# A change to a kernel

A Trainium2 kernel in raw Bass for eight cores. Each change is traced through the code before it is run; then its result is given, and at the end why.

## The inputs

From the reference program:

~~~python
D_MODEL = 2048
BATCH = 8
SEQ = 2048
DEPTH = 1
CHUNK = 64
N_META = 16
E_CONV = D_MODEL // 2
E_SSM = D_MODEL // 2
CONV_WIDTH = 31
SSM_GROUP = 16
SSM_STATE = 64
N_SSM_GROUPS = E_SSM // SSM_GROUP
NORM_EPS = 1e-6
LN_EPS = 1e-5
DT_MIN = 1e-3
DT_MAX = 1e-1
IN_SPLITS = (E_CONV, E_CONV, E_CONV, E_SSM, E_SSM, D_MODEL, D_MODEL)
IN_WIDTH = sum(IN_SPLITS)
kernel_name = "gated_conformer_s5_hybrid_block"
def setup_inputs(seed: int = 0) -> dict:
    key = jax.random.key(seed)
    ks = jax.random.split(key, 24)
    f32 = jnp.float32
    nrm = lambda k, shape, scale: jax.random.normal(k, shape, f32) * scale
    n_idx = jnp.arange(SSM_STATE, dtype=f32)
    lam_re = -0.5 + 0.01 * jax.random.normal(ks[10], (N_SSM_GROUPS, SSM_STATE), f32)
    lam_im = math.pi * n_idx[None, :] + 0.01 * jax.random.normal(ks[11], (N_SSM_GROUPS, SSM_STATE), f32)
    log_step = jax.random.uniform(ks[12], (N_SSM_GROUPS,), f32,
                                  math.log(DT_MIN), math.log(DT_MAX))
    return {
        "x": nrm(ks[0], (BATCH, SEQ, D_MODEL), 1.0),
        "meta": nrm(ks[1], (N_META, D_MODEL), 1.0),
        "norm_g": 1.0 + nrm(ks[2], (D_MODEL,), 0.01),
        "w_in": nrm(ks[3], (D_MODEL, IN_WIDTH), D_MODEL ** -0.5),
        "b_gate": nrm(ks[4], (2 * D_MODEL,), 0.01),
        "dw_w": nrm(ks[5], (CONV_WIDTH, 1, E_CONV), CONV_WIDTH ** -0.5),
        "dw_b": nrm(ks[6], (E_CONV,), 0.01),
        "ln_g": 1.0 + nrm(ks[7], (E_CONV,), 0.01),
        "ln_b": nrm(ks[8], (E_CONV,), 0.01),
        "w_conv": nrm(ks[9], (E_CONV, D_MODEL), E_CONV ** -0.5),
        "lam_re": lam_re,
        "lam_im": lam_im,
        "log_step": log_step,
        "b_re": nrm(ks[13], (N_SSM_GROUPS, SSM_STATE, SSM_GROUP), (2 * SSM_GROUP) ** -0.5),
        "b_im": nrm(ks[14], (N_SSM_GROUPS, SSM_STATE, SSM_GROUP), (2 * SSM_GROUP) ** -0.5),
        "c_re": nrm(ks[15], (N_SSM_GROUPS, SSM_GROUP, SSM_STATE), (2 * SSM_STATE) ** -0.5),
        "c_im": nrm(ks[16], (N_SSM_GROUPS, SSM_GROUP, SSM_STATE), (2 * SSM_STATE) ** -0.5),
        "d_skip": nrm(ks[17], (E_SSM,), 1.0),
        "w_glu": nrm(ks[18], (E_SSM, E_SSM), E_SSM ** -0.5),
        "b_glu": nrm(ks[19], (E_SSM,), 0.01),
        "w_ssm": nrm(ks[20], (E_SSM, D_MODEL), E_SSM ** -0.5),
        "w_out": nrm(ks[21], (D_MODEL, D_MODEL), D_MODEL ** -0.5),
        "final_g": 1.0 + nrm(ks[22], (D_MODEL,), 0.01),
    }
~~~

## The kernel

This version passes the check below. Parts that the changes do not touch are left out, as marked.

~~~python
import math
from contextlib import ExitStack
import numpy as np
import concourse.bass as bass
import concourse.mybir as mybir
from concourse.bass_utils import run_bass_kernel_spmd
F32 = mybir.dt.float32
BF16 = mybir.dt.bfloat16
I32 = mybir.dt.int32
AF = mybir.ActivationFunctionType
ALU = mybir.AluOpType
D = 2048
# ... lines 13 to 16 left out
NORM_EPS = 1e-6
# ... lines 18 to 27 left out
XM0 = CONST0 + 15360
US0 = XM0 + 66048
D0 = US0 + 32768
PR_LRE, PR_LIM, PR_STP, PR_D16, PR_LNG, PR_LNB, PR_BGLU, PR_BG = 0, 64, 128, 192, 256, 264, 272, 280
PRW = 312
class Count:
# ... lines 34 to 36 left out
    def next(self, *events):
        self.n += self.by
        for ev in events:
            if self.counted:
                assert self.value[ev] == self.n, ev
            else:
                assert ev not in self.value, ev
                self.value[ev] = self.n
        return self.sem, self.by
    def at(self, ev):
        if self.counted:
            return self.sem, self.value[ev]
        return self.sem, self.value.get(ev, 0)
    def last(self):
        return self.sem, self.n
    def end(self):
        return self.sem, max(self.value.values(), default=0)
# ... lines 54 to 62 left out
    def wait_ge(self, sem, v):
        if v > self.had.get(id(sem), 0):
            self.had[id(sem)] = v
            self.e.wait_ge(sem, v)
# ... lines 67 to 70 left out
ORDER = list(range(6, 16)) + list(range(6))
# ... lines 72 to 74 left out
ZBRANCH = [(i, i + 1) for i in range(8, 16, 2)]
ZUNITS = [(0, p) for p in [(6, 7)] + ZGATES + ZBRANCH] + [(1, p) for p in [(6, 7)] + ZBRANCH + ZGATES]
# ... lines 77 to 83 stand in the diff
def project_steps():
    yield "norm", 0
# ... lines 86 to 93 left out
    def some(kind, left, n=1):
        for _ in range(n):
# ... lines 96 to 134 left out
        for _ in range(n):
# ... lines 136 to 222 left out
    left = conv_fill()
    def fill(n):
        for _ in range(n):
# ... lines 226 to 286 left out
def merge_steps():
# ... lines 288 to 290 left out
    for i, (kind, j) in enumerate(MERGES):
        if i + 3 < 32:
            yield "pf", i + 3
        if i in (0, 8):
            for blk in ("11", "12", "22", "21"):
                yield "tb", 1 - i // 8, blk
# ... lines 297 to 339 stand in the diff
def steps():
    yield from project_steps()
# ... lines 342 to 347 left out
def build():
    nc = bass.Bass("TRN2", target_bir_lowering=False)
    def din(name, shape):
        return nc.dram_tensor(name, list(shape), F32, kind="ExternalInput").ap()
# ... lines 352 to 366 left out
    wtc_d = din("wtc", [128, 128, 48])
    out = nc.dram_tensor("out", [SEQ, D], F32, kind="ExternalOutput").ap()
# ... lines 369 to 376 stand in the diff
    with es:
        counts = []
# ... lines 379 to 382 left out
        def landed(name, n=None):
            if n is None:
                return count(name, 16)
            return [count(f"{name}{i}", 16) for i in range(n)]
        esz = {F32: 4, I32: 4, BF16: 2}
        nt = [0]
        def sb(name, shape, dt, off):
            nb = esz[dt]
            for s_ in shape[1:]:
                nb *= s_
            assert off % 32 == 0 and off >= BASE and off + nb <= TOP, (name, off, nb)
            nt[0] += 1
            h = nc.alloc_sbuf_tensor_at(f"{name}_{nt[0]}", list(shape), dt, offset=off)
            return h[tuple(slice(None) for _ in shape)]
# ... lines 397 to 407 left out
        ps = [ps2[j // 2][:, (j % 2) * 512:(j % 2 + 1) * 512] for j in range(8)]
        IDP = const("idp", [128, 240], BF16)
        NSG = const("nsg", [128, 1], F32)
        IOTOFF = coff[0]
# ... lines 412 to 428 left out
        SSQ = const("ssq", [128, 18], F32)
        RST = const("rst", [128, 18], F32)
        SQ4 = const("sq4", [128, 5], F32)
# ... lines 432 to 436 left out
        XM = sb("xm", [128, 4, 16, 512], BF16, XM0)
        XMM = sb("xmm", [128, 16, 16], BF16, XM0 + 65536)
        U = sb("u", [128, 64, 2, 8, 16], BF16, US0)
        YS = sb("ys", [128, 8, 2048], BF16, US0)
# ... lines 441 to 449 left out
        SMP = sb("smp", [128, 16, 64], F32, D0 + 94208)
# ... lines 451 to 481 left out
        MP = sb("mp", [128, 4, 8, 16], F32, D0 + 65792)
# ... lines 483 to 488 left out
        VM = [sb("vm0", [128, 512], BF16, IOTOFF), sb("vm1", [128, 512], BF16, LWOFF + 4096)]
# ... lines 490 to 503 left out
        YC = sb("yc", [128, 8, 2048], BF16, D0)
        YCS = [sb(f"ycs{i}", [128, 1024], BF16, D0 + 90112 + 2048 * i) for i in range(2)]
        ZS = sb("zs", [128, 3, 8, 128], BF16, D0 + 32768)
        ZT = {n: sb("zt", [128, 8, 512], BF16, D0 + 40960 + 8192 * i) for i, n in enumerate(("t4", "t2", "t1"))}
        ZW = [sb(f"zw{i}", [128, 2, 16, 128], BF16, D0 + 65536 + 8192 * i) for i in range(3)]
        ZO = {n: sb(f"zo{n}", [128, 512], BF16, D0 + 94208 + 1024 * i) for i, n in enumerate(ZOUT)}
        ZA = [sb(f"za{i}", [128, 512], F32, LWOFF + 5120 * i) for i in range(2)]
# ... lines 511 to 536 stand in the diff
        pool_made = count("pool_made")
        prm_in, g1r_in, dwb_in, wgl_in, fg_in = [landed(n) for n in ("prm_in", "g1r_in", "dwb_in", "wgl_in", "fg_in")]
        xt_in, wu_in, wr_in = landed("xt_in", 3), landed("wu_in", 8), landed("wr_in", 4)
        gst_out, ug_in, bct_in, tt_in = landed("gst_out", 2), landed("ug_in", 2), landed("bct_in", 4), landed("tt_in", 2)
        ys_in, wb_in, cast_out = landed("ys_in", 4), landed("wb_in", 4), landed("cast_out", 8)
        wtc_in, ag_in, zr_in, ycs_in = landed("wtc_in", 2), landed("ag_in", 2), landed("zr_in", 6), landed("ycs_in", 2)
        zw_in, zo_out = landed("zw_in", 3), dict(zip(ZOUT, landed("zo_out", 4)))
        gr_in, mv_in = landed("gr_in", 4), landed("mv_in", 4)
# ... lines 545 to 552 stand in the diff
                return tile_done.sem, 0
            if tile in act_read.value:
                return act_read.at(tile)
# ... lines 556 to 560 left out
        def quarters(bk):
            return [(slice(32 * q, 32 * q + 16), ps[bk][32 * q:32 * q + 16, 0:128]) for q in range(4)]
        def av(nb, j):
            return A[:, nb * 64:(nb + 1) * 64, j, :]
        def lwv(i, q):
# ... lines 566 to 588 stand in the diff
            left = {1: lambda k: raw[:, 0, k], 2: lambda k: raw[:, 0, k + 8], 3: lambda k: ZS[:, 2, k],
# ... lines 590 to 595 left out
        def z_place(u, n):
            half, tiles = ZUNITS[u]
            r, b = ZOUT[n]
            return tiles[r], 2 * half + b
        def tensor_prog(e):
# ... lines 601 to 647 left out
            for kind, *a in steps():
# ... lines 649 to 854 left out
                elif kind == "zp":
                    u, n = a
                    half = ZUNITS[u][0]
# ... lines 858 to 864 left out
                    left, right = z_product(u, n)
# ... lines 866 to 868 left out
                elif kind in ("ms", "mc"):
# ... lines 870 to 876 left out
                    if i in (0, 16):
                        w.wait_ge(*dve_made.at(("zm", ZUNITS.index((1, (14, 15) if i else (6, 7))), 4)))
                    chan_mm(bk, MV[i % 4], ys_cols if kind == "ms" else yc_cols, n, 8).then_inc(
# ... lines 880 to 904 stand in the diff
            zn = 0
            w.wait_ge(*tile_done.at(("gain", 1)))
            e.copy(out=GF[:, 0:1024], in_=ps2[0]).then_inc(*act_read.next(("gain", 0), ("gain", 1)))
            for kind, *a in steps():
                if kind == "norm":
# ... lines 910 to 915 left out
                    e.activation(out=XS[i % 2][0:n, :], in_=XT[i % 3][0:n, :], func=AF.Square, accum_out=q).then_inc(
# ... lines 917 to 1124 left out
                elif kind == "zp":
# ... lines 1126 to 1136 left out
                    i, blk = z_place(u, n)
# ... lines 1138 to 1144 left out
                    if i < 16:
                        e.activation(out=ZO[n], in_=ps[bank["zp", u, n]], func=AF.Silu).then_inc(*act_read.next(("zp", u, n)))
                    else:
                        e.activation(out=ZO[n], in_=ps[bank["zp", u, n]], func=AF.Tanh, bias=BGH[:, i - 16:i - 15],
                                     scale=0.5).then_inc(*act_read.next(("zp", u, n)))
                elif kind == "op":
# ... lines 1151 to 1216 stand in the diff
            def step_done():
                return dve_made.next(("par", dve_made.n))
            w.wait_ge(*pool_made.at("io0"))
            e.tensor_scalar(out=IDP, in0=io0, scalar1=0.0, scalar2=None, op0=ALU.is_equal).then_inc(*dve_made.next("ident"))
            e.memset(ON1, 1.0).then_inc(*dve_made.next("ones"))
            w.wait_ge(*pool_made.at("v32"))
# ... lines 1223 to 1247 left out
            for kind, *a in steps():
# ... lines 1249 to 1259 left out
                elif kind == "trans":
# ... lines 1261 to 1264 left out
                    if t == "m":
                        dst, src = XMM, pT[:, 0:256].rearrange("p (k t) -> p k t", k=16)
                    else:
                        dst = XM[:, t // 4, 0:8, (t % 4) * 128:(t % 4 + 1) * 128]
# ... lines 1269 to 1628 left out
                elif kind == "zm":
                    u, n = a
                    i, blk = z_place(u, n)
                    if i >= 16:
                        continue
                    dst = (YS if i < 8 else YC)[:, i % 8, blk * 512:(blk + 1) * 512]
                    w.wait_ge(*act_read.at(("zp", u, n)))
                    e.tensor_tensor(out=dst, in0=dst, in1=ZO[n], op=ALU.mult).then_inc(*dve_made.next(("zm", u, n)))
                elif kind in ("ms", "mc"):
# ... lines 1638 to 1654 stand in the diff
                    k = slice(4 * h, 4 * h + 4)
                    t11, t12, t22, t21 = [TB[b][:, k] for b in ("11", "12", "22", "21")]
                    for blk in {"t1": ("11", "12"), "t3": ("22",), "t2": (), "t4": ("21",)}[name]:
                        w.wait_ge(*tb_in[blk].at(c))
                    if name in ("t2", "t4"):
                        w.wait_ge(*dve_made.at(("tw", c, "t1" if name == "t2" else "t2", h)))
                    out_, p, q = {"t1": (t11, t12, t11), "t3": (t12, t22, t12), "t2": (t22, t22, t11),
# ... lines 1662 to 1712 stand in the diff
                    elif n == 7:
                        half(h22, h22).then_inc(*dve_made.next(("o22", u)))
# ... lines 1715 to 1768 stand in the diff
                return e.iota(ap, pattern, base=base, channel_multiplier=cm, allow_small_or_imprecise_dtypes=True)
            e.memset(UM, 0.0).then_inc(*pool_made.next("um0"))
            iota(io0, [[1, 240]], 0, -1).then_inc(*pool_made.next("io0"))
# ... lines 1772 to 1780 left out
            iota(v32.bitcast(I32), [[0, 1]], 0, 1).then_inc(*pool_made.next("v32"))
# ... lines 1782 to 1786 left out
            for kind, *a in steps():
# ... lines 1788 to 1875 left out
                elif kind == "pf":
# ... lines 1877 to 1881 left out
                        w.wait_ge(*tile_done.at(("zp", max(u for u in range(NZ) if u % 3 == 1), 4)))
# ... lines 1883 to 1906 stand in the diff
                if SEQ17[i] == "m":
                    return e.dma_start(out=XT[i % 3][0:16, :], in_=meta)
                return e.dma_start(out=XT[i % 3], in_=x_t[SEQ17[i]])
# ... lines 1910 to 1915 left out
            for kind, *a in steps():
# ... lines 1917 to 1951 left out
                elif kind == "zm":
                    u, n = a
                    i, blk = z_place(u, n)
# ... lines 1955 to 1979 left out
                elif kind == "tb":
                    c, blk = a
# ... lines 1982 to 1984 left out
                    else:
                        name = {b: t for t, b in TPLACE.items()}[blk]
                        w.wait_ge(*wt_out[name].at(0))
                        if name in ("t1", "t2"):
                            w.wait_ge(*dve_made.at(("tw", 1, "t4", 1)))
                    w.wait_ge(*cast_out[2 * n + h].at(0))
                    e.dma_start(out=TB[blk], in_=wo_b[n][:, 8 * h:8 * h + 8, :]).then_inc(*tb_in[blk].next(c))
                elif kind == "tw":
                    c, name, h = a
# ... lines 1994 to 2002 stand in the diff
                    else:
                        n, h = 2 * c + int(blk[1]) - 1, int(blk[0]) - 1
                        w.wait_ge(*cast_out[2 * n + h].at(0))
                        src = wo_b[n][:, 8 * h:8 * h + 8, :]
                    e.dma_start(out=W7[c][blk], in_=src).then_inc(*w7_in[c][blk].next(0))
# ... lines 2008 to 2070 stand in the diff
            prog(Counting())
        for c in counts:
            c.counted, c.n = True, 0
        with nc.allow_non_contiguous_dma(reason="small parameter layouts"):
            with nc.Block() as block:
                @block.sync
                def _(e):
                    sync_prog(e)
                @block.tensor
                def _(e):
                    tensor_prog(e)
                @block.scalar
                def _(e):
                    scalar_prog(e)
                @block.vector
                def _(e):
                    vector_prog(e)
                @block.gpsimd
                def _(e):
# ... lines 2090 to 2145 left out
~~~

## The check

Each version is built for the chip and then run in the instruction-level simulator with its race detector on. The run must end, and the outputs must be finite and agree with the reference within bounds. A version can fail by a data race, a semaphore race, a deadlock, NaN or inf, wrong values, a read of memory that it has not written, or a refusal by the build. The simulator fills memory that was never written with NaN and refuses most reads of bytes that still belong to an earlier tile.

## Change 1, to the kernel above

~~~diff
--- before.py
+++ after.py
@@ -77,7 +77,8 @@
 NZ = len(ZUNITS)
 ZLAST = NZ // 2 - 1
 ZOUT = {2: (0, 0), 3: (0, 1), 7: (1, 1), 4: (1, 0)}
-NU = 16
+UNITS = [(0, 0), (1, 0), (0, 1), (1, 1)] + [(q, c) for q in range(2, 8) for c in range(2)]
+NU = len(UNITS)
 TSUMS = ("t1", "t3", "t2", "t4")
 TPLACE = {"t1": "11", "t3": "12", "t2": "22", "t4": "21"}
 CASTS = [("o", n, h) for n in range(4) for h in range(2)]
@@ -297,43 +298,38 @@
         if i == 17:
             for blk in ("11", "21", "22"):
                 yield "w7", 0, blk
-            yield "x5", 0
-        for n in range(4):
+            yield "x5", 0, 0
+        if i == 31:
+            yield "x5", 0, 1
+        for n in (range(4) if i < 31 else (2, 3, 0, 1)):
             yield "m" + kind, j, n
             if i in sums and n in (1, 3):
                 yield ("tw",) + sums[i] + (n // 2,)
-            if i == 31 and n == 1:
-                yield "s12", 0
-    yield from (("s4", 0), ("s3", 0), ("x5", 1), ("x5", 2))
-    for blk in ("11", "21", "t2", "t1"):
+            if n == 3 and kind == "c":
+                yield "msp", j
+    yield from (("s12", 0), ("s4", 0), ("s3", 0), ("x5", 1, 0), ("x5", 1, 1))
+    for blk in ("11", "21", "t2", "t1", "22", "t3", "t4"):
         yield "w7", 1, blk
 def out_steps():
     yield ("fg",)
-    for u in range(NU):
+    for u, (q, c) in enumerate(UNITS):
+        ahead = UNITS[u + 1][0] if u + 1 < NU and UNITS[u + 1][1] == 0 else None
+        last = UNITS[u - 1] if u > 0 else (0, 0)
         for n in (1, 2, 6, 5, 3, 7, 4):
             yield "op", u, n
-            if n == 5 and u + 1 < 8:
-                yield "s12", u + 1
-            if n == 3 and u + 1 < 8:
-                yield "s4", u + 1
-            if n == 7 and u + 1 < 8:
-                yield "s3", u + 1
+            if n == 2 and last[1] == 1 and last[0] < 4:
+                yield "mld", last[0] + 4
             if n == 6 and u > 0:
                 yield "sq", u - 1
-            if n == 5 and 0 < u < 9:
-                yield "x5", u + 2
-                if u == 8:
-                    yield "x5", 11
-            if n == 5 and u >= 8:
-                yield "gin", u
-            if n == 3 and u > 8:
-                yield "fin", u - 1, 0
-                if u + 3 < NU:
-                    yield "x5", u + 3
-            if n == 4 and u > 8:
-                yield "fin", u - 1, 1
-            if n == 3 and 8 <= u + 1 and 9 <= u + 1 < NU:
-                yield "sin", u + 1
+            if ahead is not None and n in (5, 3, 7):
+                yield {5: "s12", 3: "s4", 7: "s3"}[n], ahead
+            if n == 3 and last[1] == 1:
+                yield "fin", last[0]
+                if last[0] + 2 < 8:
+                    for i in range(2):
+                        yield "x5", last[0] + 2, i
+            if n == 4 and u > 0 and last[1] == 0:
+                yield "part", u - 1
             if n == 3 and u == NU - 1:
                 yield ("gfg",)
     yield ("tail",)
@@ -369,8 +365,7 @@
     scr = nc.dram_tensor("gscr", [32, 128, 2048], BF16).ap()
     wo_b = nc.dram_tensor("wob", [4, 128, 16, 512], BF16).ap()
     wt_b = {n: nc.dram_tensor(f"w{n}b", [128, 8, 512], BF16).ap() for n in TSUMS}
-    s_b = nc.dram_tensor("sb", [7, 128, 3, 8, 128], BF16).ap()
-    h_b = nc.dram_tensor("hb", [8, 128, 2, 1024], F32).ap()
+    m_b = nc.dram_tensor("mb", [4, 128, 16, 256], BF16).ap()
     x_t = x.rearrange("(c t) d -> t c d", t=16)
     out_t = out.rearrange("(c t) d -> t c d", t=16)
     es = ExitStack()
@@ -511,26 +506,27 @@
         ZV = [sb(f"zv{i}", [128, 512], F32, LWOFF + 2048 + 5120 * i) for i in range(2)]
         GR = [sb(f"gr{i}", [128, 2048], BF16, D0 + 81920 + 4096 * i) for i in range(4)]
         MA = [sb(f"ma{i}", [128, 512], F32, D0 + 57344 + 2048 * i) for i in range(2)]
-        M = sb("m", [128, 16, 2048], BF16, XM0)
+        M = sb("m", [128, 8, 16, 256], BF16, XM0)
         MV = [sb(f"mv{i}", [128, 8, 128], BF16, D0 + 73728 + 2048 * i) for i in range(4)]
         def block(name, off, shape=(8, 512), dt=BF16):
             return sb(name, [128] + list(shape), dt, off)
-        us, ys = [US0 + 8192 * i for i in range(4)], [D0 + 8192 * i for i in range(4)]
+        us, ys, ms = [[o + 8192 * i for i in range(8)] for o in (US0, D0, XM0)]
         TB = {"11": block("tb", D0 + 32768), "12": block("tb", D0 + 40960), "22": block("tb", D0 + 49152),
               "21": block("tb", D0 + 65536)}
         W7 = [{"11": block("w", us[0]), "21": block("w", us[1]), "22": block("w", us[2])},
               {"11": block("w", ys[0]), "21": block("w", ys[1]), "t2": block("w", ys[2]), "t1": block("w", ys[3]),
-               "22": block("w", us[0]), "t3": block("w", us[1]), "t4": block("w", D0 + 49152)}]
+               "22": block("w", ms[4]), "t3": block("w", ms[5]), "t4": block("w", ms[6])}]
         for n in TSUMS:
             W7[0][n] = TB[TPLACE[n]]
+        MPR = [block("mp", ms[i], (16, 256)) for i in range(4)]
         FG = sb("fg", [128, 2048], F32, LWOFF)
         SQ2 = sb("sq2", [128, 16], F32, LWOFF + 8224)
-        HX = [block("hx", o, (2, 1024), F32) for o in (us[3], D0 + 81920, D0 + 90112, D0 + 40960)]
-        HG = [block("hg", o, (2, 1024), F32) for o in (D0 + 32768, us[2])]
-        SA = [block("sa", o, (2, 8, 128)) for o in (D0 + 61440, D0 + 65536)]
-        S4 = [block("s4", o, (8, 128)) for o in (D0 + 73728, D0 + 65536 + 4096)]
-        TT1, TU, TV = [block("tp", D0 + 75776 + 2048 * i, (512,), F32) for i in range(3)]
-        JK = [block("jk", D0 + 57344 + 2048 * i, (1024,)) for i in range(2)]
+        HX = [[block("hx", o, (2048,), F32) for o in (us[3], D0 + 81920)],
+              [block("hx", o, (2048,), F32) for o in (D0 + 73728, D0 + 90112)]]
+        SA = [block("sa", o, (2, 8, 128)) for o in (D0 + 61440, ms[7])]
+        S4 = [block("s4", o, (8, 128)) for o in (D0 + 57344, ms[7] + 4096)]
+        TU, TV = [block("tp", o, (512,), F32) for o in (D0 + 59392, ms[7] + 6144)]
+        JK = [block("jk", IOTOFF + 2048 * i, (1024,)) for i in range(2)]
         tile_done = count("tile_done")
         act_read, act_made = count("act_read"), count("act_made")
         dve_read, dve_made = count("dve_read"), count("dve_made")
@@ -545,8 +541,9 @@
         tb_in = dict(zip(TB, landed("tb_in", 4)))
         w7_in = [dict(zip(w, landed(f"w7_in{c}_", 7))) for c, w in enumerate(W7)]
         wt_out = dict(zip(TSUMS, landed("wt_out", 4)))
-        x5_in, h5_out, last_out = landed("x5_in", 4), landed("h5_out", 4), landed("last_out", 4)
-        s_out, s_in, hg_in, hg_out = landed("s_out"), landed("s_in", 2), landed("hg_in", 2), landed("hg_out", 2)
+        m_out, mp_in = landed("m_out"), landed("mp_in", 4)
+        x5_in, h5_out = [[landed(f"{n}{s_}_", 2) for s_ in range(2)] for n in ("x5_in", "h5_out")]
+        last_out = landed("last_out", 4)
         bank = {}
         def read_out(tile):
             if tile is None:
@@ -566,23 +563,16 @@
             return LW[:, i, :, 4 * q:4 * q + 4].rearrange("p t g -> p g t").unsqueeze(3).broadcast_to([128, 4, 8, 16])
         def bcv(i, q):
             return BCT[q % 4][:, :, i, :].unsqueeze(2).broadcast_to([128, 4, 8, 16])
-        def mt(k, t):
-            return M[:, k, t * 128:(t + 1) * 128]
-        def pair(u):
-            return u if u < 8 else 15 - u
-        def hx(u):
-            return u % 3 if u < 8 else (2, 0, 1, 3)[u % 4]
-        def sbuf(u):
-            return 0 if u < 8 else u % 2
-        def low(t):
-            return M[:, 0:8, t * 128:(t + 1) * 128]
-        def high(t):
-            return M[:, 8:16, t * 128:(t + 1) * 128]
+        def mrow(j, n):
+            return M[:, 2 * n:2 * n + 2, j, :]
+        def low(q, i):
+            return MPR[q % 4][:, 0:8, i * 128:(i + 1) * 128]
+        def high(q, i):
+            return MPR[q % 4][:, 8:16, i * 128:(i + 1) * 128]
         def o_product(u, n):
-            q, i = pair(u), sbuf(u)
-            left = {1: lambda k: mt(k, 2 * q), 2: lambda k: mt(k + 8, 2 * q), 3: lambda k: S4[i][:, k],
-                    4: lambda k: mt(k + 8, 2 * q + 1), 5: lambda k: SA[i][:, 0, k], 6: lambda k: SA[i][:, 1, k],
-                    7: lambda k: mt(k, 2 * q + 1)}[n]
+            q = UNITS[u][0]
+            left = {1: low(q, 0), 2: high(q, 0), 3: S4[q % 2], 4: high(q, 1), 5: SA[q % 2][:, 0], 6: SA[q % 2][:, 1],
+                    7: low(q, 1)}[n]
             return left, {1: "11", 2: "21", 3: "22", 4: "t4", 5: "t1", 6: "t2", 7: "t3"}[n]
         def z_product(u, n):
             n0, raw = 2 * ZUNITS[u][0], ZW[u % 3]
@@ -880,25 +870,22 @@
                         *tile_done.next((kind, j, n)))
                 elif kind == "op":
                     u, n = a
-                    c = u // 8
+                    q, c = UNITS[u]
                     left, blk = o_product(u, n)
                     bk = next8()
                     w.wait_ge(*take(("op", u, n), bk))
-                    if u < 8:
-                        w.wait_ge(*dve_made.at(("m", ORDER[-1], u // 2)))
-                    if n in (5, 6, 3):
-                        if u <= 8:
-                            w.wait_ge(*dve_made.at(({5: "s1", 6: "s2", 3: "s4"}[n], pair(u))))
-                        else:
-                            w.wait_ge(*s_in[u % 2].at(u))
-                    if n == 7 and u < 8:
-                        w.wait_ge(*dve_made.at(("s3", u)))
+                    if q < 4:
+                        w.wait_ge(*dve_made.at(("m", ORDER[-1], q // 2)))
+                    else:
+                        w.wait_ge(*mp_in[q % 4].at(q))
+                    if n in (5, 6, 3, 7):
+                        w.wait_ge(*dve_made.at(({5: "s1", 6: "s2", 3: "s4", 7: "s3"}[n], q)))
                     if c == 0 and blk in TSUMS:
                         w.wait_ge(*dve_made.at(("tw", 0, blk, 1)))
                     else:
                         w.wait_ge(*w7_in[c][blk].at(0))
                     for k in range(8):
-                        last = e.matmul(ps[bk], left(k), W7[c][blk][:, k, :], start=k == 0, stop=k == 7)
+                        last = e.matmul(ps[bk], left[:, k], W7[c][blk][:, k, :], start=k == 0, stop=k == 7)
                     last.then_inc(*tile_done.next(("op", u, n)))
         def scalar_prog(e):
             w = Waits(e)
@@ -1151,66 +1138,60 @@
                     u, n = a
                     if n == 1:
                         if u > 0:
-                            w.wait_ge(*pool_made.at(("h11", u - 1)))
-                            w.wait_ge(*dve_read.at(("op", u - 1, 6)))
+                            w.wait_ge(*pool_made.at(("h21", u - 1)))
                         else:
-                            w.wait_ge(*tile_done.at(("mc", ORDER[-1], 3)))
+                            w.wait_ge(*dve_made.at(("m", ORDER[-1], 1)))
                         w.wait_ge(*tile_done.at(("op", u, 1)))
-                        e.activation(out=TT1, in_=ps[bank["op", u, 1]], func=AF.Copy, scale=0.5).then_inc(
+                        e.activation(out=TU, in_=ps[bank["op", u, 1]], func=AF.Copy, scale=0.5).then_inc(
                             *act_read.next(("op", u, 1)))
-                    if u == 7 and n in (1, 2, 6):
-                        blk = {1: "22", 2: "t3", 6: "t4"}[n]
-                        w.wait_ge(*tile_done.at(("op", 7, n)))
-                        if blk in TSUMS:
-                            w.wait_ge(*wt_out[blk].at(0))
-                        e.dma_start(out=W7[1][blk], in_=wt_b[blk] if blk in TSUMS else wo_b[3][:, 8:16, :]).then_inc(
-                            *w7_in[1][blk].next(0))
                 elif kind == "sq":
                     u, = a
-                    q = pair(u)
-                    w.wait_ge(*pool_made.at(("h12", u)))
+                    q, c = UNITS[u]
                     w.wait_ge(*pool_made.at(("h21", u)))
                     for i in range(2):
-                        acc = (SSQ if u < 8 else SQ2)[:, 2 * q + i:2 * q + i + 1]
+                        t = 2 * q + i
                         if u > 0:
                             w.wait_ge(*act_made.at(("hsq", u - 1, i)))
-                        e.activation(out=JK[i], in_=HX[hx(u)][:, i], func=AF.Square, accum_out=acc).then_inc(
-                            *act_made.next(("hsq", u, i)))
-                    if u >= 8:
-                        w.wait_ge(*dve_made.at("part"))
+                        e.activation(out=JK[i], in_=HX[q % 2][i][:, 1024 * c:1024 * c + 1024], func=AF.Square,
+                                     accum_out=(SQ2 if c else SSQ)[:, t:t + 1]).then_inc(*act_made.next(("hsq", u, i)))
+                    if c == 1:
+                        w.wait_ge(*dve_made.at(("part", q)))
                         w.wait_ge(*act_made.at(("hsq", u, 1)))
                         for i in range(2):
                             t = 2 * q + i
                             last = e.activation(out=SQ2[:, t:t + 1], in_=SQ2[:, t:t + 1], func=AF.Sqrt, bias=SSQ[:, t:t + 1],
                                                 scale=1.0 / D)
-                        last.then_inc(*act_made.next(("hrms", u)))
+                        last.then_inc(*act_made.next(("hrms", q)))
                 elif kind == "tail":
                     u = NU - 1
-                    t = 2 * pair(u)
-                    h, g = HX[hx(u)], HG[u % 2]
+                    q = UNITS[u][0]
+                    t = 2 * q
+                    h = HX[q % 2]
                     w.wait_ge(*dve_made.at(("h22", u)))
-                    e.activation(out=JK[1][:, 0:512], in_=h[:, 1, 512:1024], func=AF.Square, accum_out=SQ4[:, 0:1]).then_inc(
+                    w.wait_ge(*act_made.at(("hsq", u - 1, 1)))
+                    e.activation(out=JK[1][:, 0:512], in_=h[1][:, 1536:2048], func=AF.Square, accum_out=SQ4[:, 0:1]).then_inc(
                         *act_made.next(("hsq", u, 1)))
                     w.wait_ge(*dve_made.at(("h12", u)))
-                    e.activation(out=JK[0], in_=h[:, 0], func=AF.Square, accum_out=SQ2[:, t:t + 1]).then_inc(
+                    e.activation(out=JK[0], in_=h[0][:, 1024:2048], func=AF.Square, accum_out=SQ2[:, t:t + 1]).then_inc(
                         *act_made.next(("hsq", u, 0)))
                     w.wait_ge(*act_made.at(("hsq", u, 0)))
+                    w.wait_ge(*dve_made.at(("part", q)))
                     e.activation(out=SQ2[:, t:t + 1], in_=SQ2[:, t:t + 1], func=AF.Sqrt, bias=SSQ[:, t:t + 1],
-                                 scale=1.0 / D).then_inc(*act_made.next(("hrms", u, 0)))
+                                 scale=1.0 / D).then_inc(*act_made.next(("hrms", q, 0)))
                     w.wait_ge(*dve_made.at(("h21", u)))
-                    e.activation(out=JK[1][:, 512:1024], in_=h[:, 1, 0:512], func=AF.Square, accum_out=SQ4[:, 1:2]).then_inc(
+                    e.activation(out=JK[1][:, 512:1024], in_=h[1][:, 1024:1536], func=AF.Square, accum_out=SQ4[:, 1:2]).then_inc(
                         *act_made.next(("hsq", u, 2)))
                     w.wait_ge(*act_made.at(("hsq", u, 2)))
                     w.wait_ge(*dve_made.at("part1"))
                     e.activation(out=SQ4[:, 1:2], in_=SQ4[:, 1:2], func=AF.Sqrt, bias=SQ4[:, 2:3], scale=1.0 / D).then_inc(
-                        *act_made.next(("hrms", u, 1)))
+                        *act_made.next(("hrms", q, 1)))
                     w.wait_ge(*dve_made.at(("gfg", 1)))
                     for i in range(2):
-                        w.wait_ge(*dve_made.at(("hinv", u, i)))
-                        e.activation(out=g[:, i], in_=g[:, i], func=AF.Copy, scale=RST[:, t + i:t + i + 1]).then_inc(
-                            *act_made.next(("gout", i)))
+                        w.wait_ge(*dve_made.at(("hinv", q, i)))
+                        e.activation(out=h[i][:, 0:1024], in_=h[i][:, 0:1024], func=AF.Copy,
+                                     scale=RST[:, t + i:t + i + 1]).then_inc(*act_made.next(("gout", i)))
                         w.wait_ge(*act_made.at(("gout", i)))
-                        e.dma_start(out=out_t[t + i][:, 0:1024], in_=g[:, i]).then_inc(*last_out[2 + i].next(0))
+                        e.dma_start(out=out_t[t + i][:, 0:1024], in_=h[i][:, 0:1024]).then_inc(*last_out[2 + i].next(0))
         def vector_prog(e):
             w = Waits(e)
             zn = 0
@@ -1638,17 +1619,18 @@
                     j, n = a
                     i = MERGES.index((kind[1], j))
                     g = GR[i % 4][:, n * 512:(n + 1) * 512]
-                    mo = M[:, j, n * 512:(n + 1) * 512]
+                    mo = mrow(j, n)
                     w.wait_ge(*gr_in[i % 4].at(i))
                     w.wait_ge(*tile_done.at((kind, j, n)))
                     if kind == "ms":
-                        e.scalar_tensor_tensor(out=mo, in0=g, scalar=1.0, in1=ps[bank[kind, j, n]], op0=ALU.add,
+                        e.scalar_tensor_tensor(out=mo, in0=g.rearrange("p (q t) -> p q t", q=2), scalar=1.0,
+                                               in1=ps[bank[kind, j, n]].rearrange("p (q t) -> p q t", q=2), op0=ALU.add,
                                                op1=ALU.mult).then_inc(*dve_read.next((kind, j, n)))
                     else:
                         e.scalar_tensor_tensor(out=MA[n % 2], in0=g, scalar=1.0, in1=ps[bank[kind, j, n]], op0=ALU.add,
                                                op1=ALU.mult).then_inc(*dve_read.next((kind, j, n)))
                         w.wait_ge(*dve_read.at((kind, j, n)))
-                        e.scalar_tensor_tensor(out=mo, in0=mo, scalar=0.5, in1=MA[n % 2], op0=ALU.mult,
+                        e.scalar_tensor_tensor(out=mo, in0=mo, scalar=0.5, in1=MA[n % 2].rearrange("p (q t) -> p q t", q=2), op0=ALU.mult,
                                                op1=ALU.add).then_inc(*dve_made.next(("m", j, n)))
                 elif kind == "tw":
                     c, name, h = a
@@ -1662,51 +1644,54 @@
                                   "t4": (t21, t21, t22)}[name]
                     e.tensor_tensor(out=out_, in0=p, in1=q, op=ALU.subtract).then_inc(*dve_made.next(("tw", c, name, h)))
                 elif kind == "s12":
-                    u, = a
-                    w.wait_ge(*dve_made.at(("m", ORDER[-1], u // 2)))
-                    if u > 0:
-                        w.wait_ge(*tile_done.at(("op", u - 1, 5)))
-                        w.wait_ge(*s_out.at(u - 1))
-                    e.tensor_tensor(out=SA[0][:, 0], in0=low(2 * u + 1), in1=high(2 * u + 1), op=ALU.add).then_inc(
-                        *dve_made.next(("s1", u)))
-                    w.wait_ge(*dve_made.at(("s1", u)))
-                    e.tensor_tensor(out=SA[0][:, 1], in0=SA[0][:, 0], in1=low(2 * u), op=ALU.subtract).then_inc(
-                        *dve_made.next(("s2", u)))
+                    q, = a
+                    if q < 4:
+                        w.wait_ge(*dve_made.at(("m", ORDER[-1], q // 2)))
+                    else:
+                        w.wait_ge(*mp_in[q % 4].at(q))
+                    if q == 1:
+                        w.wait_ge(*m_out.end())
+                    if q >= 2:
+                        w.wait_ge(*tile_done.at(("op", UNITS.index((q - 2, 1)), 3)))
+                    sa = SA[q % 2]
+                    e.tensor_tensor(out=sa[:, 0], in0=low(q, 1), in1=high(q, 1), op=ALU.add).then_inc(*dve_made.next(("s1", q)))
+                    w.wait_ge(*dve_made.at(("s1", q)))
+                    e.tensor_tensor(out=sa[:, 1], in0=sa[:, 0], in1=low(q, 0), op=ALU.subtract).then_inc(
+                        *dve_made.next(("s2", q)))
                 elif kind == "s4":
-                    u, = a
-                    w.wait_ge(*dve_made.at(("s2", u)))
-                    if u > 0:
-                        w.wait_ge(*tile_done.at(("op", u - 1, 3)))
-                    else:
-                        w.wait_ge(*tile_done.at(("mc", ORDER[-1], 3)))
-                    e.tensor_tensor(out=S4[0], in0=high(2 * u), in1=SA[0][:, 1], op=ALU.subtract).then_inc(
-                        *dve_made.next(("s4", u)))
+                    q, = a
+                    w.wait_ge(*dve_made.at(("s2", q)))
+                    e.tensor_tensor(out=S4[q % 2], in0=high(q, 0), in1=SA[q % 2][:, 1], op=ALU.subtract).then_inc(
+                        *dve_made.next(("s4", q)))
                 elif kind == "s3":
-                    u, = a
-                    e.tensor_tensor(out=low(2 * u + 1), in0=low(2 * u), in1=low(2 * u + 1), op=ALU.subtract).then_inc(
-                        *dve_made.next(("s3", u)))
+                    q, = a
+                    e.tensor_tensor(out=low(q, 1), in0=low(q, 0), in1=low(q, 1), op=ALU.subtract).then_inc(
+                        *dve_made.next(("s3", q)))
                 elif kind == "op":
                     u, n = a
                     if n == 1:
                         continue
-                    h = HX[hx(u)]
-                    h11, h12, h21, h22 = h[:, 0, 0:512], h[:, 0, 512:1024], h[:, 1, 0:512], h[:, 1, 512:1024]
+                    q, c = UNITS[u]
+                    h11, h12, h21, h22 = [HX[q % 2][i][:, 1024 * c + 512 * j:1024 * c + 512 * j + 512]
+                                          for i in range(2) for j in range(2)]
                     p = ps[bank["op", u, n]]
                     def half(out_, add):
                         return e.scalar_tensor_tensor(out=out_, in0=p, scalar=0.5, in1=add, op0=ALU.mult, op1=ALU.add)
-                    w.wait_ge(*x5_in[hx(u)].at(u))
+                    w.wait_ge(*x5_in[q % 2][0 if n in (2, 3) else 1].at(q))
                     w.wait_ge(*tile_done.at(("op", u, n)))
                     if n == 2:
                         half(h11, h11).then_inc(*dve_read.next(("op", u, 2)))
+                        w.wait_ge(*dve_read.at(("op", u, 2)))
+                        w.wait_ge(*act_read.at(("op", u, 1)))
+                        e.tensor_tensor(out=h11, in0=h11, in1=TU, op=ALU.add).then_inc(*dve_made.next(("h11", u)))
                     elif n == 6:
-                        w.wait_ge(*act_read.at(("op", u, 1)))
-                        if u > 0:
-                            w.wait_ge(*pool_made.at(("h21", u - 1)))
-                        half(TU, TT1).then_inc(*dve_read.next(("op", u, 6)))
+                        half(TU, TU).then_inc(*dve_read.next(("op", u, 6)))
                     elif n == 5:
                         w.wait_ge(*dve_read.at(("op", u, 6)))
                         if u > 0:
                             w.wait_ge(*pool_made.at(("h22", u - 1)))
+                        else:
+                            w.wait_ge(*m_out.end())
                         half(TV, TU).then_inc(*dve_read.next(("op", u, 5)))
                     elif n == 3:
                         half(h12, h12).then_inc(*dve_read.next(("op", u, 3)))
@@ -1715,54 +1700,49 @@
                         half(TU, TU).then_inc(*dve_read.next(("op", u, 7)))
                     else:
                         half(h21, h21).then_inc(*dve_read.next(("op", u, 4)))
-                    if u == NU - 1 and n in (2, 3, 7, 4):
-                        dst, add, ev = {2: (h11, TT1, "h11"), 3: (h12, TV, "h12"), 7: (h22, TV, "h22"), 4: (h21, TU, "h21")}[n]
+                    if u == NU - 1 and n in (3, 7, 4):
+                        dst, add, ev = {3: (h12, TV, "h12"), 7: (h22, TV, "h22"), 4: (h21, TU, "h21")}[n]
                         w.wait_ge(*dve_read.at(("op", u, n)))
-                        if n == 2:
-                            w.wait_ge(*act_read.at(("op", u, 1)))
                         e.tensor_tensor(out=dst, in0=dst, in1=add, op=ALU.add).then_inc(*dve_made.next((ev, u)))
-                elif kind == "sq":
+                elif kind == "part":
                     u, = a
-                    if u == 7:
-                        w.wait_ge(*act_made.at(("hsq", 7, 1)))
-                        e.tensor_scalar(out=SSQ[:, 0:16], in0=SSQ[:, 0:16], scalar1=1.0 / D, scalar2=NORM_EPS, op0=ALU.mult,
-                                        op1=ALU.add).then_inc(*dve_made.next("part"))
+                    q = UNITS[u][0]
+                    c = slice(2 * q, 2 * q + 2)
+                    w.wait_ge(*act_made.at(("hsq", u, 1)))
+                    e.tensor_scalar(out=SSQ[:, c], in0=SSQ[:, c], scalar1=1.0 / D, scalar2=NORM_EPS, op0=ALU.mult,
+                                    op1=ALU.add).then_inc(*dve_made.next(("part", q)))
                 elif kind == "fin":
-                    u, part = a
-                    t = 2 * pair(u)
-                    if part == 0:
-                        w.wait_ge(*act_made.at(("hrms", u)))
-                        e.reciprocal(out=RST[:, t:t + 2], in_=SQ2[:, t:t + 2]).then_inc(*dve_made.next(("hinv", u)))
-                        w.wait_ge(*dve_made.at(("hinv", u)))
-                        w.wait_ge(*fg_in.at(0))
-                        h, f = HX[hx(u)], FG[:, 1024:2048]
-                    else:
-                        w.wait_ge(*hg_in[u % 2].at(u))
-                        h, f = HG[u % 2], FG[:, 0:1024]
+                    q, = a
+                    t = 2 * q
+                    w.wait_ge(*act_made.at(("hrms", q)))
+                    e.reciprocal(out=RST[:, t:t + 2], in_=SQ2[:, t:t + 2]).then_inc(*dve_made.next(("hinv", q)))
+                    w.wait_ge(*dve_made.at(("hinv", q)))
+                    w.wait_ge(*fg_in.at(0))
                     for i in range(2):
-                        last = e.scalar_tensor_tensor(out=h[:, i], in0=h[:, i], scalar=RST[:, t + i:t + i + 1], in1=f,
-                                                      op0=ALU.mult, op1=ALU.mult)
-                    last.then_inc(*dve_made.next(("hn", u, part)))
+                        h = HX[q % 2][i]
+                        e.scalar_tensor_tensor(out=h, in0=h, scalar=RST[:, t + i:t + i + 1], in1=FG, op0=ALU.mult,
+                                               op1=ALU.mult).then_inc(*dve_made.next(("hn", q, i)))
                 elif kind == "gfg":
-                    u = NU - 1
-                    w.wait_ge(*hg_in[u % 2].at(u))
+                    q = UNITS[NU - 1][0]
                     for i in range(2):
-                        e.tensor_tensor(out=HG[u % 2][:, i], in0=HG[u % 2][:, i], in1=FG[:, 0:1024], op=ALU.mult).then_inc(
-                            *dve_made.next(("gfg", i)))
+                        h = HX[q % 2][i][:, 0:1024]
+                        w.wait_ge(*act_made.at(("hsq", NU - 2, i)))
+                        e.tensor_tensor(out=h, in0=h, in1=FG[:, 0:1024], op=ALU.mult).then_inc(*dve_made.next(("gfg", i)))
                 elif kind == "tail":
                     u = NU - 1
-                    t = 2 * pair(u)
-                    h = HX[hx(u)]
+                    q = UNITS[u][0]
+                    t = 2 * q
                     w.wait_ge(*act_made.at(("hsq", u, 1)))
                     e.scalar_tensor_tensor(out=SQ4[:, 2:3], in0=SQ4[:, 0:1], scalar=1.0 / D, in1=SSQ[:, t + 1:t + 2],
                                            op0=ALU.mult, op1=ALU.add).then_inc(*dve_made.next("part1"))
                     for i in range(2):
-                        w.wait_ge(*act_made.at(("hrms", u, i)))
+                        h = HX[q % 2][i][:, 1024:2048]
+                        w.wait_ge(*act_made.at(("hrms", q, i)))
                         e.reciprocal(out=RST[:, t + i:t + i + 1], in_=(SQ4[:, 1:2] if i else SQ2[:, t:t + 1])).then_inc(
-                            *dve_made.next(("hinv", u, i)))
-                        w.wait_ge(*dve_made.at(("hinv", u, i)))
-                        e.scalar_tensor_tensor(out=h[:, i], in0=h[:, i], scalar=RST[:, t + i:t + i + 1], in1=FG[:, 1024:2048],
-                                               op0=ALU.mult, op1=ALU.mult).then_inc(*dve_made.next(("hn", u, i)))
+                            *dve_made.next(("hinv", q, i)))
+                        w.wait_ge(*dve_made.at(("hinv", q, i)))
+                        e.scalar_tensor_tensor(out=h, in0=h, scalar=RST[:, t + i:t + i + 1], in1=FG[:, 1024:2048],
+                                               op0=ALU.mult, op1=ALU.mult).then_inc(*dve_made.next(("hn", q, i)))
         def gpsimd_prog(e):
             w = Waits(e)
             def iota(ap, pattern, base, cm):
@@ -1883,24 +1863,21 @@
                     e.dma_start(out=MV[i % 4], in_=(wss_d if what == "s" else wcv_d)[j]).then_inc(*mv_in[i % 4].next(i))
                 elif kind == "op":
                     u, n = a
-                    if n in (1, 6, 5) or u == NU - 1:
+                    if n not in (3, 7, 4) or u == NU - 1:
                         continue
-                    h = HX[hx(u)]
-                    if n == 2:
-                        w.wait_ge(*act_read.at(("op", u, 1)))
-                        w.wait_ge(*dve_read.at(("op", u, 2)))
-                        dst, add, ev = h[:, 0, 0:512], TT1, "h11"
-                    elif n == 3:
+                    q, c = UNITS[u]
+                    if n == 3:
                         w.wait_ge(*dve_read.at(("op", u, 5)))
                         w.wait_ge(*dve_read.at(("op", u, 3)))
-                        dst, add, ev = h[:, 0, 512:1024], TV, "h12"
+                        i, j, add, ev = 0, 1, TV, "h12"
                     elif n == 7:
                         w.wait_ge(*dve_made.at(("o22", u)))
-                        dst, add, ev = h[:, 1, 512:1024], TV, "h22"
+                        i, j, add, ev = 1, 1, TV, "h22"
                     else:
                         w.wait_ge(*dve_read.at(("op", u, 4)))
-                        dst, add, ev = h[:, 1, 0:512], TU, "h21"
-                    e.tensor_tensor(out=dst, in0=dst, in1=add, op=ALU.add).then_inc(*pool_made.next((ev, u)))
+                        i, j, add, ev = 1, 0, TU, "h21"
+                    h = HX[q % 2][i][:, 1024 * c + 512 * j:1024 * c + 512 * j + 512]
+                    e.tensor_tensor(out=h, in0=h, in1=add, op=ALU.add).then_inc(*pool_made.next((ev, u)))
         def sync_prog(e):
             w = Waits(e)
             def load_x(i):
@@ -1994,9 +1971,20 @@
                     if c == 1 and h == 1:
                         w.wait_ge(*dve_made.at(("tw", 1, name, 1)))
                         e.dma_start(out=wt_b[name], in_=TB[TPLACE[name]]).then_inc(*wt_out[name].next(0))
+                elif kind == "msp":
+                    j, = a
+                    w.wait_ge(*dve_made.at(("m", j, 3)))
+                    e.dma_start(out=m_b[:, :, j, :].rearrange("q p t -> p q t"), in_=M[:, 4:8, j, :]).then_inc(*m_out.next(j))
+                elif kind == "mld":
+                    q, = a
+                    w.wait_ge(*tile_done.at(("op", UNITS.index((q - 4, 1)), 4)))
+                    w.wait_ge(*m_out.end())
+                    e.dma_start(out=MPR[q % 4], in_=m_b[q - 4]).then_inc(*mp_in[q % 4].next(q))
                 elif kind == "w7":
                     c, blk = a
-                    w.wait_ge(*tile_done.at(("mc", ORDER[-1], 3) if c else ("ms", ORDER[-1], 3)))
+                    w.wait_ge(*tile_done.at(("mc", ORDER[-1], 1) if c else ("ms", ORDER[-1], 3)))
+                    if c == 1 and blk in ("22", "t3", "t4"):
+                        w.wait_ge(*m_out.end())
                     if blk in TSUMS:
                         w.wait_ge(*wt_out[blk].at(0))
                         src = wt_b[blk]
@@ -2008,63 +1996,28 @@
                 elif kind == "fg":
                     e.dma_start(out=FG, in_=final_g.partition_broadcast(128)).then_inc(*fg_in.next(0))
                 elif kind == "x5":
-                    u, = a
-                    if u == 0:
+                    q, i = a
+                    if q >= 2:
+                        w.wait_ge(*h5_out[q % 2][i].at(q - 2))
+                    elif (q, i) == (0, 0):
                         w.wait_ge(*tile_done.at(("ms", ORDER[-1], 3)))
-                    elif u < 3:
-                        w.wait_ge(*dve_read.at(("mc", ORDER[-3 if u == 1 else -1], 3)))
-                    elif u == 11:
-                        w.wait_ge(*tile_done.at(("op", 7, 7)))
-                    else:
-                        v = max(i for i in range(u) if hx(i) == hx(u))
-                        w.wait_ge(*h5_out[hx(u)].at(v))
-                        w.wait_ge(*act_made.at(("hsq", v, 1)))
-                    q, c = pair(u), slice(1024 * (u // 8), 1024 * (u // 8) + 1024)
-                    e.dma_start(out=HX[hx(u)], in_=x_t[2 * q:2 * q + 2, :, c].rearrange("t c d -> c t d")).then_inc(
-                        *x5_in[hx(u)].next(u))
-                elif kind == "s4":
-                    u, = a
-                    if u < 7:
-                        w.wait_ge(*dve_made.at(("s4", u)))
-                        e.dma_start(out=s_b[u][:, 0:2], in_=SA[0]).then_inc(*s_out.next((u, 0)))
-                        e.dma_start(out=s_b[u][:, 2], in_=S4[0]).then_inc(*s_out.next(u))
-                elif kind == "sq":
-                    u, = a
-                    if u < 8:
-                        w.wait_ge(*pool_made.at(("h21", u)))
-                        e.dma_start(out=h_b[u], in_=HX[hx(u)]).then_inc(*h5_out[hx(u)].next(u))
-                elif kind == "sin":
-                    u, = a
-                    w.wait_ge(*tile_done.at(("op", 7, 4) if u == 9 else ("op", u - 2, 3)))
-                    w.wait_ge(*s_out.at(6))
-                    e.dma_start(out=SA[u % 2], in_=s_b[pair(u)][:, 0:2]).then_inc(*s_in[u % 2].next((u, 0)))
-                    e.dma_start(out=S4[u % 2], in_=s_b[pair(u)][:, 2]).then_inc(*s_in[u % 2].next(u))
-                elif kind == "gin":
-                    u, = a
-                    q = pair(u)
-                    w.wait_ge(*h5_out[hx(q)].at(q))
-                    if u >= 10:
-                        w.wait_ge(*hg_out[u % 2].at(u - 2))
-                    else:
-                        w.wait_ge(*tile_done.at(("op", 7, 3)))
-                    e.dma_start(out=HG[u % 2], in_=h_b[q]).then_inc(*hg_in[u % 2].next(u))
+                    elif (q, i) == (0, 1):
+                        w.wait_ge(*dve_read.at(("mc", ORDER[-3], 3)))
+                    else:
+                        w.wait_ge(*dve_read.at(("mc", ORDER[-1], 1)))
+                    e.dma_start(out=HX[q % 2][i], in_=x_t[2 * q + i]).then_inc(*x5_in[q % 2][i].next(q))
                 elif kind == "fin":
-                    u, part = a
-                    q = pair(u)
-                    w.wait_ge(*dve_made.at(("hn", u, part)))
-                    if part == 0:
-                        e.dma_start(out=out_t[2 * q:2 * q + 2, :, 1024:2048].rearrange("t c d -> c t d"),
-                                    in_=HX[hx(u)]).then_inc(*h5_out[hx(u)].next(u))
-                    else:
-                        e.dma_start(out=out_t[2 * q:2 * q + 2, :, 0:1024].rearrange("t c d -> c t d"),
-                                    in_=HG[u % 2]).then_inc(*hg_out[u % 2].next(u))
+                    q, = a
+                    for i in range(2):
+                        w.wait_ge(*dve_made.at(("hn", q, i)))
+                        e.dma_start(out=out_t[2 * q + i], in_=HX[q % 2][i]).then_inc(*h5_out[q % 2][i].next(q))
                 elif kind == "tail":
-                    u = NU - 1
-                    t = 2 * pair(u)
+                    q = UNITS[NU - 1][0]
                     for i in range(2):
-                        w.wait_ge(*dve_made.at(("hn", u, i)))
-                        e.dma_start(out=out_t[t + i][:, 1024:2048], in_=HX[hx(u)][:, i]).then_inc(*last_out[i].next(0))
-            for c in h5_out + hg_out + last_out:
+                        w.wait_ge(*dve_made.at(("hn", q, i)))
+                        e.dma_start(out=out_t[2 * q + i][:, 1024:2048], in_=HX[q % 2][i][:, 1024:2048]).then_inc(
+                            *last_out[i].next(0))
+            for c in h5_out[0] + h5_out[1] + last_out:
                 w.wait_ge(*c.end())
         programs = [tensor_prog, scalar_prog, vector_prog, gpsimd_prog, sync_prog]
         for prog in programs:
~~~

### Trace

1. Hunks in order, no judgement.
- `UNITS`: 16 (pair q, column half c) units: (0,0),(1,0),(0,1),(1,1), then (2,0),(2,1)…(7,1).
- Step generators: `x5` per row, `msp`, `mld`, `part`; n order 2,3,0,1 at i=31; `s12/s4/s3` per pair.
- DRAM: `m_b` replaces `s_b`, `h_b`.
- Buffers: `M` [8,16,256]; `MPR` on ms[0..3]; W7[1] 22/t3/t4 on ms[4..6]; SA[1], S4[1], TV on ms[7]; HX whole rows; TU at D0+59392; JK at IOTOFF.
- Semaphores: `m_out`, `mp_in`, `x5_in`, `h5_out`.
- Programs of PE, ACT, DVE, Pool and SP follow these.

2. Space. `M` is 8·16·256·2 = 65536 bytes at XM0, the size of the old M; M[:,q] is the 8192 bytes at ms[q], the shape of `MPR[q]`. In ms[7]: SA[1] 0–4096, S4[1] 4096–6144, TV 6144–8192. It fits. HX rows are 8192 bytes: us[3], D0+81920 (GR0, GR1), D0+73728 (MV0–3), D0+90112 (GR2, GR3). The end, D0+98304, lies at the end of the old HX[2]. JK is 4096 bytes at IOTOFF; the constants after IOTOFF are left out, so that span cannot be checked.

3. M writes. `mrow(j,n)` is [128,2,256] and the operands are rearranged to match. Do quarters 2n,2n+1 hold the tokens that `low(q,i)` expects? Column block n·512 splits into pairs of 256 tokens, and i picks 128 of them. Closed. The i=31 order 2,3,0,1 makes ("m",ORDER[-1],1) the last event, and `w7`, `x5` and ACT's first TU write now name n=1. The table `sums` is left out, so whether a `tw` falls at i=31 is not visible.

4. Spill. `msp` waits `("m", j, 3)`; n=2 was counted earlier in every order, so M[:,4:8,j] is complete. Sixteen DMAs share `m_out`; readers only use `m_out.end()`, the full 256. The Trainium skill's DMA page warns against intermediate values on a shared semaphore; none is used. W7[1] 22/t3/t4, SA[1] (`q == 1`) and TV (`u == 0`) all wait for that end. S4[1] follows through s2. Closed.

5. Reload. u=3: `mld` 4 waits op 2, n=4, the last matmul on MPR[0]; DVE's reads of q=0 precede matmuls n=3 and n=7 through s4 and s3. u=4: `mld` 5; u=6: 6; u=8: 7. First uses: s12(4) at u=7, then q=5 at u=9, 6 at u=11, 7 at u=13, each waiting `mp_in[q % 4].at(q)`. Closed.

6. SA and S4. s12(1) runs at u=0, s12(2) at u=3 waiting op 2 n=3, s12(3) at u=5 waiting op 3 n=3, s12(7) at u=13 waiting op 11 n=3. n=3 is the last SA/S4 reader in 1,2,6,5,3,7,4. `s3` overwrites low(q,1) after s1, and s4's wait for s2 covers s1. Both c units then read the same modified low(q,1). S4[0] and TU lie on MA; S4 follows the last m through s2, and ACT waits for the last m. Closed.

7. x5. (0,1) waits the read of i=29, which used GR1; GR0 was i=28. (1,0) and (1,1) wait the last mc read, so MV and GR2/3 are free. For q≥2 the wait is `h5_out[q % 2][i].at(q - 2)`; that store follows `hn`, which follows `hrms`, which follows both hsq reads. Closed.

8. TU and TV across a unit. ACT writes TU after pool h21(u-1), the last reader. DVE n=2 waits act_read, adds TU into h11, then n=6 does `half(TU, TU)`, whose TU input came from ACT under the same wait. TV waits pool h22(u-1), which is counted after h12. Is h11 visible to ACT's square? Pool's h22 waits o22 on `dve_made`, counted after h11, and ACT waits the later h21. Closed.

9. Deadlock. u=3: SP issues mld 4, then fin 0; fin 0 needs hrms(0), from sq(2) at n=6 of u=3, which needs pool h21(2) and part(0), the latter at u=1 n=4. x5(2) follows the store, and DVE needs it only at u=4. The middle trip u=6 (fin 2, x5 4) repeats this. No cycle.

10. Statistics in the middle. part(q) is emitted one unit after the c=0 unit: q=0 at u=1, q=1 at u=2, q=2 at u=5, q=7 at u=15. Its consumer for q<7 is ACT, with `w.wait_ge(*dve_made.at(("part", q)))`. Good.

11. Statistics at the end. At u=15, n=4 yields `op`, then `part` 14, then `tail`. DVE's last instructions are:
- half(h21), then the h21 add;
- part(7), writing `SSQ[:, c]` with c = 14:16, after waiting hsq(14,1), then incrementing `("part", 7)`;
- tail: `w.wait_ge(*act_made.at(("hsq", u, 1)))`, then "part1", reading `in1=SSQ[:, t + 1:t + 2]`, column 15.

Does the wait on hsq(15,1) carry part(7)? ACT issues hsq(15,1) after waiting only `("h22", u)` and hsq(14,1). ACT's own wait on `("part", q)` stands later, after hsq(15,0). h22 is counted before h21 and before part(7). So hsq(15,1) can finish before part(7) starts.

12. Does anything else order that pair? DVE has no wait on `dve_made` at or above part(7) before part1; `gfg` is at n=3, earlier, and no `fin` follows at u=15. The two are adjacent engine instructions on DVE, a read after write of SSQ column 15 without a semaphore. The Trainium skill's VectorE page says the DRAIN does not make a same-engine read-after-write safe, and that a small statistic was read stale this way. The code itself waits before such reads elsewhere: s1 before s2, `hinv` before use, op 2 before the h11 add. In the old version "part" ran at sq(7), with many waits on later DVE events before part1.

13. Remaining tail. ACT's sqrt of SQ2[:,14] waits part(7); gfg waits hsq(14,i) and the gout scaling waits gfg and hinv. The final stores are covered by last_out. These close.

14. Weighing. The unordered SSQ access holds on every schedule in the ordering graph: the only wait between part(7) and part1 does not descend from part(7). No earlier certain fault was found; JK's span and `sums` remain unseen. The forecast is a data race on SSQ between part(7) and part1 on the vector engine.

Verdict before the run: it fails with a data race (chance of passing: 12 in 100).

### Result

The version read memory that it had not written, or went out of bounds.

~~~text
RuntimeError: Attempt to read data for sbuf tensor mp_171_213 (id: 176) accessed memory that's potentially conflicting with
  - m_152_194 (line 390, 
~~~

## Trying a fix

The message's reader is `mp_171_213`. Counting `sb` calls from `M` as 152 passes four `MV`, four `TB`, three and seven `W7` tiles, so 171 is `MPR[0]`. The owner is `m_152_194`; line 390, which is its allocation in `sb`, belongs to that entry, and the message is cut there. The merge fills ms[0] through `mrow`, a view of `M`; `mld` first writes `MPR[0]` for q=4. Yet the changed `low` and `high` read `MPR[q % 4]` for every q, starting with `s12` of 0. Same bytes, but still owned by `M`. Reads for q below 4 have to name `M[:, q]`; later ones name the reloaded tile. Mending both helpers covers PE, s12, s4 and s3 for all four quarters. The separate race of steps 11 and 12 gets its missing wait too.

~~~diff
--- before.py
+++ after.py
@@ -567,7 +567,7 @@
             return M[:, 2 * n:2 * n + 2, j, :]
         def low(q, i):
-            return MPR[q % 4][:, 0:8, i * 128:(i + 1) * 128]
+            return (M[:, q] if q < 4 else MPR[q % 4])[:, 0:8, i * 128:(i + 1) * 128]
         def high(q, i):
-            return MPR[q % 4][:, 8:16, i * 128:(i + 1) * 128]
+            return (M[:, q] if q < 4 else MPR[q % 4])[:, 8:16, i * 128:(i + 1) * 128]
         def o_product(u, n):
             q = UNITS[u][0]
@@ -1734,4 +1734,5 @@
                     t = 2 * q
                     w.wait_ge(*act_made.at(("hsq", u, 1)))
+                    w.wait_ge(*dve_made.at(("part", q)))
                     e.scalar_tensor_tensor(out=SQ4[:, 2:3], in0=SQ4[:, 0:1], scalar=1.0 / D, in1=SSQ[:, t + 1:t + 2],
                                            op0=ALU.mult, op1=ALU.add).then_inc(*dve_made.next("part1"))
~~~

Each quarter is now read through the handle that last wrote it, at the same addresses and in the same shape, and `s3` writes through that handle too. The added wait names `part` of 7, issued earlier on DVE, so it cannot deadlock, and it orders `SSQ` column 15. No count or space changes. The remaining risk is a fault the first stop hid, above all the unseen constants beneath `JK`. Chance of passing: 77 in 100.

The patched version passed the check.

The pass confirms that the refused reads are gone; the patched version was not run on a chip. The `low` and `high` edits change only the tensor name: addresses, shapes and order stay, so they quiet the check for the same program. The wait on `("part", q)` adds real order, but no run tested it alone, so that it was needed rests on the code. No overlap between engines and no part of the change is given up.

## Why change 1 failed

The deciding rule comes from the check: it refuses most reads through one tensor of bytes that another tensor holds, even where a semaphore orders the write before the read. The old kernel was safe because `mt`, `low` and `high` were views of `M`, the tensor that the merge wrote.

The addresses are identical: quarter q of `M` is 16·256·2 = 8192 bytes at `ms[q]`, and readers wait for `("m", ORDER[-1], q // 2)`. From the code, a chip would fetch the right bytes, so only the checker objects to this (not run on a chip).

The second rule is that of the Trainium skill's VectorE page: a DVE instruction that reads what the one before it wrote needs a semaphore wait. Previously "part" ran at sq(7) and many later DVE waits stood before "part1".

The trace in hindsight. Step 5 stopped short: "First uses: s12(4) at u=7" is true of the reloaded quarters, but `MPR` is read before any reload, by `s12` for q = 0 and by op n=1 and n=2 of u=0. Step 2 noted that M[:,q] coincides with `MPR[q]`, and step 3 closed on token layout alone; neither asked under which name those bytes were written. `mo = mrow(j, n)` beside `return MPR[q % 4][...]` showed it. Step 14's "No earlier certain fault was found" therefore missed one, and its forecast of a data race is not what the run reported: the refused read comes at the first pair, the SSQ access at the last unit.

The second fault, steps 11 and 12, stands on the code: nothing orders part(7) before "part1" on DVE. No printed run reached it unmended. The patched version lacks it, because `w.wait_ge(*dve_made.at(("part", q)))` now precedes part1.

To carry over. When a change puts a second tensor over the bytes of a live one and redirects reads to it, list every index of the new reader, the first ones included, and check that the last write of the bytes before each read went through that same tensor.
